# A change to a kernel

A Trainium2 kernel in Tile. Each change is traced through the code before it is run; then its result is given, and at the end why.

## The inputs

From the reference program:

~~~python
D_MODEL = 1024
BATCH = 1
SEQ = 256
DEPTH = 1
RET_HEADS = 4
RET_DV = D_MODEL // RET_HEADS
RET_DK = RET_DV // 2
RET_CHUNK = 128
SC_WIDTH = D_MODEL
CONV_WIDTH = 3
NSA_DH = 64
NSA_HEADS = D_MODEL // NSA_DH
NSA_KV_HEADS = 4
NSA_HPG = NSA_HEADS // NSA_KV_HEADS
CMP_BLOCK = 32
CMP_STRIDE = 16
CMP_HIDDEN = 256
SLC_BLOCK = 64
N_SELECT = 16
WINDOW = 512
Q_CHUNK = 64
D_FF = ((8 * D_MODEL // 3 + 127) // 128) * 128
N_BRANCH = 3
EPS = 1e-6
NEG = -1e30
FORCE = 1e6
RET_QK_W = RET_HEADS * RET_DK
RET_V_W = RET_HEADS * RET_DV
NSA_Q_W = NSA_HEADS * NSA_DH
NSA_KV_W = NSA_KV_HEADS * NSA_DH
IN_SPLITS = (RET_QK_W, RET_QK_W, RET_V_W, RET_V_W, SC_WIDTH, SC_WIDTH, SC_WIDTH,
             NSA_Q_W, 6 * NSA_KV_W, 3 * NSA_HEADS, N_BRANCH * D_MODEL)
IN_WIDTH = sum(IN_SPLITS)
IN_OFFSETS = tuple(np.cumsum(IN_SPLITS)[:-1].tolist())
kernel_name = 'hybrid_retention_shortconv_nsa_block'
_drawn_inputs = setup_inputs
def setup_inputs(seed: int = 0) -> dict:
    key = jax.random.key(seed)
    ks = jax.random.split(key, 17)
    nrm = jax.random.normal
    f32 = jnp.float32
    return {
        'x': nrm(ks[0], (BATCH, SEQ, D_MODEL), f32),
        'attn_norm_w': 1.0 + 0.02 * nrm(ks[1], (DEPTH, D_MODEL), f32),
        'w_in': nrm(ks[2], (DEPTH, D_MODEL, IN_WIDTH), f32) * D_MODEL ** -0.5,
        'ret_norm_w': 1.0 + 0.02 * nrm(ks[3], (DEPTH, RET_V_W), f32),
        'w_ret_out': nrm(ks[4], (DEPTH, RET_V_W, D_MODEL), f32) * RET_V_W ** -0.5,
        'sc_conv_w': nrm(ks[5], (DEPTH, CONV_WIDTH, SC_WIDTH), f32) * CONV_WIDTH ** -0.5,
        'w_sc_out': nrm(ks[6], (DEPTH, SC_WIDTH, D_MODEL), f32) * SC_WIDTH ** -0.5,
        'nsa_cmp_pos': 0.02 * nrm(ks[7], (DEPTH, 2, CMP_BLOCK, NSA_DH), f32),
        'nsa_cmp_w1': nrm(ks[8], (DEPTH, 2, CMP_BLOCK * NSA_DH, CMP_HIDDEN), f32) * (CMP_BLOCK * NSA_DH) ** -0.5,
        'nsa_cmp_w2': nrm(ks[9], (DEPTH, 2, CMP_HIDDEN, NSA_DH), f32) * CMP_HIDDEN ** -0.5,
        'w_nsa_out': nrm(ks[10], (DEPTH, NSA_Q_W, D_MODEL), f32) * NSA_Q_W ** -0.5,
        'w_mix_out': nrm(ks[11], (DEPTH, D_MODEL, D_MODEL), f32) * D_MODEL ** -0.5,
        'ffn_norm_w': 1.0 + 0.02 * nrm(ks[12], (DEPTH, D_MODEL), f32),
        'w_ffn_up': nrm(ks[13], (DEPTH, D_MODEL, 2 * D_FF), f32) * D_MODEL ** -0.5,
        'ffn_conv_w': nrm(ks[14], (DEPTH, CONV_WIDTH, 2 * D_FF), f32) * CONV_WIDTH ** -0.5,
        'w_ffn_down': nrm(ks[15], (DEPTH, D_FF, D_MODEL), f32) * D_FF ** -0.5,
        'final_norm_w': 1.0 + 0.02 * nrm(ks[16], (D_MODEL,), f32),
    }
def setup_inputs(seed=0):
    import zlib
    import numpy as np
    out = dict(_drawn_inputs(seed))
    spreads = {}
    factors = {'ret_norm_w': 8.0, 'nsa_cmp_pos': 39.574, 'ffn_norm_w': 4.457, 'final_norm_w': 8.161}
    for name, (base, spread) in spreads.items():
        noise = np.random.default_rng([zlib.crc32(name.encode()), seed]).standard_normal(out[name].shape)
        drawn = base * np.exp(spread * noise) if base else spread * noise
        out[name] = __import__('jax').numpy.asarray(drawn.astype(out[name].dtype))
    for name, factor in factors.items():
        out[name] = (out[name] * factor).astype(out[name].dtype)
    return out
~~~

## The kernel

This version passes the check below.

~~~python
import math
from contextlib import ExitStack
import numpy as np
import concourse.bass as bass
import concourse.tile as tile
from concourse import mybir
from concourse._compat import with_exitstack
from concourse.masks import make_identity
F32 = mybir.dt.float32
F32R = mybir.dt.float32r
AF = mybir.ActivationFunctionType
OP = mybir.AluOpType
AX = mybir.AxisListType
PSUM = bass.MemoryType.PSUM
S = 256
D = 1024
KB = 8
NEG = -1e30
BIG = 3.0e38
EPS = 1e-6
NF = 22
RQ, RK, RV, RG = 0, 512, 1024, 2048
SB, SC, SX, NQ = 3072, 4096, 5120, 6144
KC, VC, KS, VS, KW, VW = 7168, 7424, 7680, 7936, 8192, 8448
NG, MG = 8704, 8752
CV_ATT, CV_RET, CV_FFN, CV_SC, CV_FC, CV_POS, CV_W2K, CV_W2V = 0, 8, 16, 24, 48, 180, 212, 468
CV_N = 596
CM_Z, CM_T, CM_C0, CM_C1, CM_ANY, CM_BLK, CM_SEL = 0, 128, 384, 400, 416, 418, 422
CM_N = 486
def _schedule():
    p = []
    p += [("kc", 0), ("vc", 0), ("ks", 0), ("kw", 0)]
    p += [("w1", i) for i in range(4)]
    p += [("nq", g) for g in range(4)]
    p += [("scx", j) for j in range(8)] + [("sb", j) for j in range(4)]
    p += [("rq", i) for i in range(2)] + [("rk", i) for i in range(2)]
    p += [("rv", i) for i in range(4)] + [("rg", i) for i in range(4)]
    p += [("mg", i) for i in range(12)]
    p += [("o_sc", i) for i in range(4)] + [("o_nsa", i) for i in range(4)] + [("o_ret", i) for i in range(4)]
    p += [("mix", i) for i in range(4)]
    p += [("up", j) for j in range(NF)] + [("dn", j) for j in range(NF // 2)]
    return p
_ORDER = _schedule()
_INDEX = {k: i for i, k in enumerate(_ORDER)}
@with_exitstack
def kernel_body(
    ctx: ExitStack,
    tc: tile.TileContext,
    xT: bass.AP,
    xt: bass.AP,
    wp: bass.AP,
    wv: bass.AP,
    cv: bass.AP,
    fin: bass.AP,
    cm: bass.AP,
    rc: bass.AP,
    out: bass.AP,
):
    nc = tc.nc
    V, A, T, G = nc.vector, nc.scalar, nc.tensor, nc.gpsimd
    def f32(ap):
        return ap.bitcast(F32)
    def pool(name, **kw):
        return tc.tile_pool(name=name, bufs=1, reuse_waits="tile", **kw)
    keep = ctx.enter_context(pool("keep"))
    wpool = ctx.enter_context(pool("wpool"))
    psum = ctx.enter_context(tc.tile_pool(name="psum", bufs=1, space=PSUM))
    mix_es = ctx.enter_context(ExitStack())
    def bank(tag):
        t = psum.tile([128, 512], F32, tag=tag, name=f"ps_{tag}", bufs=3 if tag == "mm" else 5)
        return t
    ident = keep.tile([128, 128], F32, name="ident")
    cvt = keep.tile([128, CV_N], F32, name="cvt")
    cmt = keep.tile([128, CM_N], F32, name="cmt")
    mhalf = keep.tile([128, 2], F32, name="mhalf")
    rethalf = keep.tile([128, 8], F32, name="rethalf")
    RAWB, SPB = 4, 5
    def ring(p, nb):
        def get():
            return [p.tile([128, 1024], F32R, tag=n, name=n, bufs=nb) for n in ("whi", "wlo")]
        return [get] * nb
    splitters, count = ring(wpool, SPB), [0]
    class Item:
        def __init__(self, srcs, consume, pull=0):
            self.srcs, self.consume, self.pull = srcs, consume, pull
            self.raw, self.parts = [], []
        def load(self):
            for ap, n in self.srcs:
                r = wpool.tile([128, 1024], F32, tag="raw", name="raw", bufs=RAWB)
                nc.sync.dma_start(r[:, :n], ap)
                self.raw.append(r)
        def split(self):
            for (ap, n), r in zip(self.srcs, self.raw):
                hi, lo = splitters[count[0] % len(splitters)]()
                count[0] += 1
                A.copy(hi[:, :n], r[:, :n])
                V.tensor_sub(lo[:, :n], r[:, :n], f32(hi[:, :n]))
                self.parts.append((hi, lo))
    def halves(name, i):
        w = wp[_INDEX[(name, i)]]
        return [(w[:, 0:1024], 1024), (w[:, 1024:2048], 1024)]
    def then(it, f, before=False):
        old = it.consume
        def go(parts):
            if before:
                f()
            old(parts)
            if not before:
                f()
        it.consume = go
        return it
    def piece(name, i, consume, **kw):
        return Item(halves(name, i), consume, **kw)
    def mm(o, l, r, start, stop):
        T.matmul(o, l, r, start=start, stop=stop, skip_group_check=True)
    def mm3(o, l, r, start, stop):
        (lh, ll), (rh, rl) = l, r
        mm(o, lh, rh, start, False)
        mm(o, lh, rl, False, False)
        mm(o, ll, rh, False, stop)
    pending = []
    def later(f):
        pending.append(f)
    def stream(items, gen=None, la=2, ls=1):
        n = len(items)
        for i in range(-la, n):
            if 0 <= i + la < n and not items[i + la].raw:
                items[i + la].load()
            if 0 <= i + ls < n and not items[i + ls].parts:
                items[i + ls].split()
            if i < 0:
                continue
            due = pending[:]
            pending.clear()
            items[i].consume(items[i].parts)
            for f in due:
                f()
            for _ in range(items[i].pull):
                if gen is not None:
                    next(gen, None)
    def f_consume(act, evac, kmajor=False):
        def go(parts):
            ah, al = act() if callable(act) else act
            ps = bank("mm")
            order = [(b, k) for k in range(KB) for b in range(2)] if kmajor else [(b, k) for b in range(2) for k in range(KB)]
            for n, (b, k) in enumerate(order):
                hi, lo = parts[b]
                c = slice(k * 128, (k + 1) * 128)
                o = ps[:, b * 256 : (b + 1) * 256]
                start = n == 0 if kmajor else k == 0
                mm3(o, (hi[:, c], lo[:, c]), (ah[:, k, :], al[:, k, :]), start, k == KB - 1)
            evac(ps)
        return go
    def t_pair(name, i0, act, evac, **kw):
        ah, al = act
        st = {}
        def go(half):
            def run(parts):
                for t in range(2):
                    if half == 0:
                        st[t] = bank("mm")
                    for q, (hi, lo) in enumerate(parts):
                        for kk in range(2):
                            k = half * 4 + q * 2 + kk
                            c = slice(kk * 512, (kk + 1) * 512)
                            a = slice(t * 128, (t + 1) * 128)
                            mm3(st[t], (ah[:, k, a], al[:, k, a]), (hi[:, c], lo[:, c]), k == 0, k == KB - 1)
                    if half == 1:
                        evac(t, st[t])
            return run
        return [piece(name, i0, go(0), **kw), piece(name, i0 + 1, go(1), **kw)]
    yp = mix_es.enter_context(pool("yp"))
    hT = [yp.tile([128, KB, S], F32R, tag=n, name=n) for n in ("hTh", "hTl")]
    M = []
    rstd = yp.tile([128, S], F32, name="rstd")
    ones = yp.tile([128, 128], F32, name="ones")
    xT_s = yp.tile([128, KB, S], F32, tag="ysch", name="xT_s")
    xw = [yp.tile([128, KB, S], F32R, tag=n, name=n) for n in ("ynsah", "ynsal")]
    sq = yp.tile([128, KB, S], F32, tag="yscl", name="sq")
    attn_w = yp.tile([128, KB], F32, name="attn_w")
    nc.scalar.dma_start(attn_w, cv[:, CV_ATT : CV_ATT + KB])
    V.memset(mhalf, -0.5)
    warm = yp.tile([128, 2], F32, name="warm")
    A.activation(warm, mhalf, AF.Exp)
    V.memset(ones, 1.0)
    make_identity(nc, ident)
    def attw(k):
        return attn_w[:, k : k + 1]
    def head_load(c):
        nc.sync.dma_start(xT_s[:, 2 * c : 2 * c + 2, :], xT[:, 2 * c : 2 * c + 2, :])
    def head_chunk(c):
        for k in range(2 * c, 2 * c + 2):
            A.activation(xw[0][:, k, :], xT_s[:, k, :], AF.Copy, scale=attw(k))
            V.scalar_tensor_tensor(
                xw[1][:, k, :], xT_s[:, k, :], attw(k), f32(xw[0][:, k, :]), op0=OP.mult, op1=OP.subtract
            )
    def head_square(c):
        cs = slice(2 * c, 2 * c + 2)
        A.activation(sq[:, cs, :], xT_s[:, cs, :], AF.Square)
    def row_rstd(ps, rs):
        V.tensor_scalar(rs, ps, 1.0 / D, EPS, op0=OP.mult, op1=OP.add)
        G.tensor_tensor(rs, rs, mhalf, op=OP.pow)
    def spread(rs, tmp, dst):
        pb = bank("aux")
        for t in range(2):
            c = slice(t * 128, (t + 1) * 128)
            V.tensor_scalar(tmp[:, c], ident, rs[:, t : t + 1], None, op0=OP.mult)
            mm(pb[:, c], ones, tmp[:, c], True, True)
        V.tensor_copy(dst, pb[:, 0:S])
    rs0 = yp.tile([128, 2], F32, name="rs0")
    def head_rstd():
        ps = bank("aux")
        for t in range(2):
            for k in range(KB):
                mm(ps[:, t : t + 1], sq[:, k, t * 128 : (t + 1) * 128], ones[:, 0:1], k == 0, k == KB - 1)
        row_rstd(ps[:, 0:2], rs0)
        spread(rs0, sq[:, 1, :], rstd)
    def head_h():
        for k in range(KB):
            V.scalar_tensor_tensor(xT_s[:, k, :], xT_s[:, k, :], attw(k), rstd, op0=OP.mult, op1=OP.mult)
            if k % 2 == 1:
                c = slice(k - 1, k + 1)
                A.copy(hT[0][:, c, :], xT_s[:, c, :])
                V.tensor_sub(hT[1][:, c, :], xT_s[:, c, :], f32(hT[0][:, c, :]))
    att_es = ExitStack()
    at = att_es.enter_context(pool("at"))
    kd = [at.tile([128, 4, 528], F32R, name=n) for n in ("kdh", "kdl")]
    vz = at.tile([128, 2, 2, 4, 128], F32R, name="vz")
    vbd = at.tile([128, 4, 4, 128], F32R, name="vbd")
    sg = at.tile([128, 2, 48], F32, name="sg")
    KCOL = {("ks", 1): 0, ("ks", 0): 128, ("kw", 0): 272, ("kw", 1): 400}
    sc_tmp = att_es.enter_context(pool("sc_tmp"))
    cp_es = ExitStack()
    cp = cp_es.enter_context(pool("cp"))
    splitters += [lambda: (lambda z: (z[:, 0, :], z[:, 1, :]))(yp.tile([128, 2, 1024], F32R, tag="m", name="w_m"))]
    blk = {}
    def cmp_raw_evac(kv):
        def evac(ps):
            p4 = ps.rearrange("p (b t) -> p b t", b=2)
            d = cp.tile([128, 4, S], F32, tag="dd", name="dd", bufs=2)
            dv = d.rearrange("p (b two) t -> p b two t", two=2)
            for par in range(2):
                r = slice(par * 64, par * 64 + 64)
                V.tensor_tensor(dv[0:64, :, par, :], p4[r], rstd[r].unsqueeze(1).to_broadcast([64, 2, S]), op=OP.mult)
            nc.scalar.dma_start(d[64:128, :, 0 : S - 1], d[0:64, :, 1:S])
            bb = cp.tile([128, 16, 2, 4, 16], F32R, tag="bb", name="bb", bufs=2)
            G.memset(f32(bb), 0.0)
            pos = cvt[:, CV_POS + 16 * kv : CV_POS + 16 * kv + 16]
            A.copy(bb[:, :, 0, 0, 15], pos)
            V.tensor_sub(bb[:, :, 1, 0, 15], pos, f32(bb[:, :, 0, 0, 15]))
            d5 = d.rearrange("p g (c l two) -> p l g c two", two=2, l=8)
            for i in range(2):
                src = d5[:, :, :, i : i + 15, 0]
                hi, lo = (bb[:, 8 * i : 8 * i + 8, x, :, 0:15] for x in range(2))
                A.copy(hi, src)
                V.tensor_sub(lo, src, f32(hi))
            blk[kv] = bb.rearrange("p l s g c -> p l (s g c)")
        return evac
    def key_evac(name):
        def evac(ps):
            p4 = ps.rearrange("p (b t) -> p b t", b=2)
            for par in range(2):
                r = slice(par * 64, par * 64 + 64)
                o = slice(64 - par * 64, 128 - par * 64)
                kv4 = [k.rearrange("p (b two) t -> p b two t", two=2) for k in kd]
                for t in range(2):
                    c = KCOL[(name, t)]
                    src = p4[r, :, t * 128 : (t + 1) * 128]
                    dst = [k[r, :, par, c : c + 128] for k in kv4]
                    A.copy(dst[0], src)
                    V.tensor_sub(dst[1], src, f32(dst[0]))
                c = min(KCOL[(name, t)] for t in range(2))
                for k in kv4:
                    nc.gpsimd.dma_start(k[o, :, par, c : c + 256], k[r, :, par, c : c + 256])
        return evac
    hid = {}
    def w1_consume(kv, half):
        def go(parts):
            if half == 0:
                hid[kv] = bank("aux")
            ps = hid[kv][:, 0:256]
            for q, (hi, lo) in enumerate(parts):
                for l in range(4):
                    lp = half * 8 + q * 4 + l
                    c = slice(l * 256, (l + 1) * 256)
                    mm(ps, blk[kv][:, lp, :], hi[:, c], lp == 0, False)
                    mm(ps, blk[kv][:, lp, :], lo[:, c], False, lp == 15)
            if half == 1:
                compress_act(kv, ps)
        return go
    def compress_act(kv, ps):
        zr = cp.tile([128, 256], F32, tag="zr", name="zr", bufs=1)
        A.copy(zr, ps)
        later(lambda: compress_gelu(kv, zr))
    def compress_gelu(kv, zr):
        a = math.sqrt(2.0 / math.pi)
        pz = bank("aux")
        z = pz[0:64, 0:256]
        mm(z, cmt[:, CM_SEL : CM_SEL + 64], zr, True, True)
        s1 = cp.tile([64, 256], F32, tag="s1", name="s1", bufs=2)
        A.activation(s1, z, AF.Square)
        V.tensor_scalar(s1, s1, 0.044715, 1.0, op0=OP.mult, op1=OP.add)
        V.tensor_mul(s1, s1, z)
        A.activation(s1, s1, AF.Tanh, scale=a)
        V.scalar_tensor_tensor(s1, s1, 1.0, z, op0=OP.add, op1=OP.mult)
        later(lambda: compress_out(kv, s1))
    def compress_out(kv, th):
        pt = bank("aux")
        for n in range(2):
            T.transpose(pt[:, n * 64 : n * 64 + 64], th[:, n * 128 : (n + 1) * 128], ident[:64, :64])
        ht = cp.tile([128, 2, 64], F32, tag="ht", name="ht", bufs=2)
        A.mul(ht, pt[:, 0:128], 0.5)
        if kv == 0:
            later(lambda: compress_k(ht))
        else:
            hr = cp.tile([128, 2, 4, 8, 16], F32, tag="dd", name="hr", bufs=2)
            hv = ht.rearrange("p n (g o c) -> p n g o c", g=4, o=1)
            for n in range(2):
                V.tensor_copy(hr[:, n], hv[:, n].to_broadcast([128, 4, 8, 16]))
            later(lambda: compress_v(hr))
    def compress_k(ht):
        pk = bank("aux")
        for n in range(2):
            w = cvt[:, CV_W2K + 128 * n : CV_W2K + 128 * n + 128]
            mm(pk[:, 0:64], w, ht[:, n, :], n == 0, n == 1)
        pkv = pk[:, 0:64].rearrange("p (g c) -> p g c", g=4)
        A.copy(kd[0][:, :, 256:272], pkv)
        V.tensor_sub(kd[1][:, :, 256:272], pkv, f32(kd[0][:, :, 256:272]))
    def compress_v(hr):
        pv = bank("aux")
        for g in range(4):
            for n in range(2):
                w = cvt[:, CV_W2V + 64 * n : CV_W2V + 64 * n + 64]
                mm(pv[:, g * 64 : g * 64 + 64], hr[:, n, g].rearrange("p a b -> p (a b)"), w, n == 0, n == 1)
        vf = cp.tile([128, 4, 4, 64], F32, tag="dd", name="vf", bufs=2)
        pv3 = pv[:, 0:256].rearrange("p (g d) -> p g d", g=4)
        for q in range(4):
            V.tensor_scalar(vf[:, :, q, :], pv3, cmt[:, CM_BLK + q : CM_BLK + q + 1], None, op0=OP.mult)
        for g in range(4):
            A.copy(vbd[:, g, :, 0:64], vf[:, g])
            V.tensor_sub(vbd[:, g, :, 64:128], vf[:, g], f32(vbd[:, g, :, 0:64]))
    def vv_evac(t, br, ps):
        rs = rs0[:, t : t + 1]
        pv = ps[:, 0:256].rearrange("p (g d) -> p g d", g=4)
        hi, lo = vz[:, t, br, :, 0:64], vz[:, t, br, :, 64:128]
        A.activation(hi, pv, AF.Copy, scale=rs)
        V.scalar_tensor_tensor(lo, pv, rs, f32(hi), op0=OP.mult, op1=OP.subtract)
    def vv_items():
        st = {}
        def go(ks, off):
            def run(parts):
                if ks[0] == 0:
                    st["a"] = [bank("mm"), bank("mm")]
                    st["w"] = bank("mm")
                for k in ks:
                    hi, lo = parts[k - off]
                    for t in range(2):
                        a = slice(t * 128, (t + 1) * 128)
                        l = (xw[0][:, k, a], xw[1][:, k, a])
                        mm3(st["a"][t][:, 0:304], l, (hi[:, 0:304], lo[:, 0:304]), k == 0, k == 7)
                        mm3(
                            st["w"][:, t * 256 : t * 256 + 256],
                            l,
                            (hi[:, 304:560], lo[:, 304:560]),
                            k == 0 and t == 0,
                            k == 7,
                        )
                if ks[-1] == 7:
                    for t in range(2):
                        vv_evac(t, 0, st["a"][t])
                        A.activation(sg[:, t, :], st["a"][t][:, 256:304], AF.Tanh, scale=rsh[:, t : t + 1])
                        V.tensor_scalar(sg[:, t, :], sg[:, t, :], 1.0, 0.5, op0=OP.add, op1=OP.mult)
                    for t in range(2):
                        vv_evac(t, 1, st["w"][:, t * 256 : t * 256 + 256])
                    cg = sg[:, 0, :].rearrange("p (h b) -> p h b", b=3)[:, :, 0:1]
                    V.tensor_scalar(cg, cg, cmt[:, CM_ANY : CM_ANY + 1], None, op0=OP.mult)
            return run
        res = []
        for ks in ([0], [1], [2, 3], [4, 5], [6, 7]):
            res.append(Item([(wv[:, j, :], 560) for j in ks], go(ks, ks[0])))
        return res
    aw_es = ExitStack()
    qs_t = {}
    sc_prod = {}
    def q_evac(g):
        def evac(ps):
            p4 = ps.rearrange("p (b t) -> p b t", b=2)
            qs = at.tile([128, 2, 2, S], F32R, tag="qs", name="qs", bufs=2)
            for par in range(2):
                r = slice(par * 64, par * 64 + 64)
                o = slice((1 - par) * 64, (1 - par) * 64 + 64)
                A.mul(qs[r, par], p4[r], 0.125)
                V.scalar_tensor_tensor(qs[o, par], p4[r], 0.125, f32(qs[r, par]), op0=OP.mult, op1=OP.subtract)
            qs_t[g] = qs
        return evac
    def soft_step(u, t, pr):
        g, par = u["g"], u["par"]
        tt = slice(t * 128, (t + 1) * 128)
        lw = qs_t[g][:, par, pr, tt]
        p = aw.tile([128, 528 if t else 272], F32, tag=f"P{t}", name=f"P{t}", bufs=4)
        st = aw.tile([128, 3], F32, tag="st", name="st", bufs=6)
        sm = aw.tile([128, 3], F32, tag="sm", name="sm", bufs=6)
        gv = sg.rearrange("p t (g a b r) -> p t g b a r", g=4, a=2, b=2)
        u["P"][(t, pr)] = p
        if t == 0:
            b0 = bank("aux")
            mm(b0[:, 0:272], lw, kd[0][:, g, 128:400], True, False)
            mm(b0[:, 0:272], lw, kd[1][:, g, 128:400], False, True)
            regs = [
                (0, b0[:, 128:144], 128, 16, CM_C0),
                (1, b0[:, 0:128], 0, 128, CM_T),
                (2, b0[:, 144:272], 144, 128, CM_T),
            ]
        else:
            b0, b1 = bank("aux"), bank("aux")
            mm(b0[:, 0:272], lw, kd[0][:, g, 0:272], True, False)
            mm(b0[:, 0:272], lw, kd[1][:, g, 0:272], False, True)
            mm(b1[:, 0:256], lw, kd[0][:, g, 272:528], True, False)
            mm(b1[:, 0:256], lw, kd[1][:, g, 272:528], False, True)
            regs = [
                (0, b0[:, 256:272], 256, 16, CM_C1),
                (1, b0[:, 0:256], 0, 256, CM_T),
                (2, b1[:, 0:256], 272, 256, CM_Z),
            ]
        for r, src, c, n, mk in regs:
            V.tensor_tensor_reduce(
                p[:, c : c + n], src, cmt[:, mk : mk + n], -1.0, BIG, OP.add, OP.min, st[:, r : r + 1]
            )
        for r, src, c, n, mk in regs:
            pp = p[:, c : c + n]
            A.activation(pp, pp, AF.Exp, bias=st[:, r : r + 1], scale=-1.0, accum_out=sm[:, r : r + 1])
        V.reciprocal(sm, sm)
        V.tensor_mul(sm, sm, gv[:, t, g, par, pr, :])
        for r, src, c, n, mk in regs:
            pp, cf = p[:, c : c + n], sm[:, r : r + 1]
            if r == 0:
                h = par + 2 * pr
                o = u["pc"][:, t].rearrange("p (s h c) -> p s h c", s=2, h=4)[:, :, h, :]
                A.activation(o, pp.unsqueeze(1).to_broadcast([128, 2, 16]), AF.Copy, scale=cf)
            elif r == 1:
                A.activation(pp, pp, AF.Copy, scale=cf)
            else:
                V.tensor_scalar(pp, pp, cf, None, op0=OP.mult)
    JOBS = [
        [(0, pr, t, (0 if t == 0 else 128), pr * 256 + t * 128) for pr in range(2) for t in range(2)],
        [(1, pr, t, (144 if t == 0 else 272), pr * 256 + t * 128) for pr in range(2) for t in range(2)],
        [(br, pr, 1, (0 if br == 0 else 400), br * 256 + pr * 128) for br in range(2) for pr in range(2)],
    ]
    def pt_step(u, j):
        pt = bank("aux")
        for br, pr, t, c, dst in JOBS[j]:
            T.transpose(pt[:, dst : dst + 128], u["P"][(t, pr)][:, c : c + 128], ident)
        ph = aw.tile([128, 512], F32R, tag="ph", name="ph", bufs=2)
        pl = aw.tile([128, 512], F32R, tag="pl", name="pl", bufs=2)
        A.copy(ph, pt)
        V.tensor_sub(pl, pt, f32(ph))
        u[j] = (ph, pl)
    def av_step(u, j):
        g = u["g"]
        ph, pl = u.pop(j)
        if j == 0:
            u["og"] = bank("aux")
        og = u["og"]
        if j < 2:
            mm(og, vz[:, 0, j, g, :], ph, j == 0, False)
            mm(og, vz[:, 0, j, g, :], pl, False, False)
        else:
            o = og.rearrange("p (b t) -> p b t", b=2)[:, :, 128:256]
            for br in range(2):
                c = slice(br * 256, br * 256 + 256)
                for x in (ph, pl):
                    mm(o, vz[:, 1, br, g, :], x[:, c].rearrange("p (b t) -> p b t", b=2), False, False)
    def pc_step(u):
        if u["pcT"] is None:
            return
        pt = bank("aux")
        for t in range(2):
            T.transpose(pt[:, t * 128 : (t + 1) * 128], u["pc"][:, t, :], ident)
        ch = u["pcT"]
        A.copy(ch, pt[:, 0:S])
        V.tensor_sub(ch[64:128], pt[64:128, 0:S], f32(ch[64:128]))
    def out_step(u):
        g, par, og = u["g"], u["par"], u["og"]
        og3 = og.rearrange("p (b t) -> p b t", b=2)
        for pr in range(2):
            mm(og3[:, pr, :], vbd[:, g, par + 2 * pr, :], u["pcT"], False, pr == 1)
        low = aw.tile([64, 2, S], F32, tag="low", name="low", bufs=1)
        A.copy(low, og3[64:128])
        V.tensor_add(u["y"][par * 64 : par * 64 + 64], og3[0:64], low)
        if par == 1:
            cs = slice(2 * g, 2 * g + 2)
            A.copy(ynsa[0][:, cs, :], u["y"])
            V.tensor_sub(ynsa[1][:, cs, :], u["y"], f32(ynsa[0][:, cs, :]))
    def attention():
        units = []
        for g in range(4):
            for par in range(2):
                units.append({"g": g, "par": par, "P": {}})
        cur = {}
        for i in range(len(units) + 1):
            u = units[i] if i < len(units) else None
            v = units[i - 1] if i else None
            if u is not None:
                if u["par"] == 0:
                    cur["pc"] = aw.tile([128, 2, 128], F32, tag="pc", name="pc", bufs=2)
                    V.memset(cur["pc"], 0.0)
                    cur["y"] = aw.tile([128, 2, S], F32, tag="y", name="y", bufs=2)
                u["y"] = cur["y"]
                u["pc"] = cur["pc"]
            for k in range(4):
                if u is not None:
                    soft_step(u, k // 2, k % 2)
                if v is not None:
                    if k < 3:
                        pt_step(v, k)
                    if k == 0:
                        v["pcT"] = aw.tile([128, S], F32R, tag="ch", name="ch", bufs=2)
                        pc_step(v)
                    if k:
                        av_step(v, k - 1)
                    if k == 3:
                        out_step(v)
                yield
    def conv3(z, w, o, first_on_act=True):
        A.activation(o, z, AF.Copy, scale=w[2])
        V.scalar_tensor_tensor(o[:, 1:S], z[:, 0 : S - 1], w[1], o[:, 1:S], op0=OP.mult, op1=OP.add)
        V.scalar_tensor_tensor(o[:, 2:S], z[:, 0 : S - 2], w[0], o[:, 2:S], op0=OP.mult, op1=OP.add)
    def scx_evac(j):
        def evac(ps):
            sx = sc_tmp.tile([128, S], F32, tag="sx", name="sx", bufs=1)
            A.copy(sx, ps[:, S : 2 * S])
            V.tensor_mul(sx, ps[:, 0:S], sx)
            u = sc_tmp.tile([128, S], F32, tag="u", name="u", bufs=3)
            conv3(sx, [cvt[:, CV_SC + 8 * i + j : CV_SC + 8 * i + j + 1] for i in range(3)], u)
            sc_prod[j] = u
        return evac
    def sb_evac(i):
        def evac(ps):
            for b in range(2):
                j = 2 * i + b
                u = sc_prod[j]
                V.tensor_mul(u, ps[:, b * S : (b + 1) * S], u)
                A.copy(ysc[0][:, j, :], u)
                V.tensor_sub(ysc[1][:, j, :], u, f32(ysc[0][:, j, :]))
        return evac
    rsh = at.tile([128, 2], F32, name="rsh")
    def scx(j, **kw):
        return piece("scx", j, f_consume(hT, scx_evac(j)), **kw)
    def sbp(j, **kw):
        return piece("sb", j, f_consume(hT, sb_evac(j)), **kw)
    def nqp(g, **kw):
        return piece("nq", g, f_consume(hT, q_evac(g)), **kw)
    def head_rest():
        head_rstd()
        V.tensor_scalar(rsh, rs0, 0.5, None, op0=OP.mult)
    vv = vv_items()
    items = vv + [
        piece("kc", 0, f_consume(xw, cmp_raw_evac(0))),
        then(piece("vc", 0, f_consume(xw, cmp_raw_evac(1))), head_h, before=True),
        piece("ks", 0, f_consume(hT, key_evac("ks"))),
        piece("w1", 0, w1_consume(0, 0)),
        piece("kw", 0, f_consume(hT, key_evac("kw"))),
        piece("w1", 1, w1_consume(0, 1)),
        nqp(0),
        piece("w1", 2, w1_consume(1, 0)),
        scx(0),
        piece("w1", 3, w1_consume(1, 1)),
        scx(1),
    ]
    then(vv[1], head_rest)
    head_load(0)
    vv[0].load()
    head_load(1)
    vv[1].load()
    head_load(2)
    head_load(3)
    nc.sync.dma_start(cvt, cv)
    nc.sync.dma_start(cmt, cm)
    head_chunk(0)
    vv[0].split()
    head_chunk(1)
    vv[1].split()
    for c in range(2, 4):
        head_chunk(c)
    for c in range(4):
        head_square(c)
    V.tensor_scalar(rethalf, cvt[:, CV_RET : CV_RET + 8], 0.5, None, op0=OP.mult)
    stream(items)
    ynsa = [yp.tile([128, KB, S], F32R, tag=n, name=n) for n in ("ynsah", "ynsal")]
    ysc = [yp.tile([128, KB, S], F32R, tag=n, name=n) for n in ("ysch", "yscl")]
    stream([sbp(0), scx(2)])
    assert not pending
    splitters.pop()
    cp_es.close()
    aw = aw_es.enter_context(pool("aw"))
    thg = {}
    def mg_evac(key):
        def evac(ps):
            th = yp.tile([128, 512], F32, tag="thg", name="thg", bufs=6)
            A.activation(th, ps, AF.Tanh, scale=0.5)
            thg[key] = th
        return evac
    def o_evac(key):
        n, j = key
        def evac(ps):
            th = thg[key]
            if not M:
                M.append(yp.tile([128, KB, S], F32, tag="m", name="m"))
            d = M[0][:, 2 * j : 2 * j + 2, :].rearrange("p b t -> p (b t)")
            if n == "o_sc":
                V.scalar_tensor_tensor(d, th, 1.0, ps, op0=OP.add, op1=OP.mult)
                return
            V.scalar_tensor_tensor(th, th, 1.0, ps, op0=OP.add, op1=OP.mult)
            V.tensor_add(d, d, th)
            if n == "o_ret":
                hi, lo = (z[:, 2 * j : 2 * j + 2, :].rearrange("p b t -> p (b t)") for z in mT)
                A.mul(hi, d, 0.5)
                V.scalar_tensor_tensor(lo, d, 0.5, f32(hi), op0=OP.mult, op1=OP.subtract)
        return evac
    GATE = {"o_ret": 0, "o_sc": 1, "o_nsa": 2}
    YY = {"o_sc": ysc, "o_nsa": ynsa}
    def mgp(n, j, **kw):
        return piece("mg", GATE[n] * 4 + j, f_consume(hT, mg_evac((n, j))), **kw)
    def op(n, j, **kw):
        return piece(n, j, f_consume(YY[n], o_evac((n, j))), **kw)
    att = attention()
    items = []
    plan = [("q", 1, 2), ("x", 3, 2), ("b", 1, 1), ("x", 4, 2), ("x", 5, 1), ("q", 2, 2)]
    plan += [("b", 2, 1), ("x", 6, 2), ("x", 7, 1), ("q", 3, 2), ("b", 3, 1)]
    for kind, i, p in plan:
        items.append({"x": scx, "b": sbp, "q": nqp}[kind](i, pull=p))
    for j in range(4):
        items += [mgp("o_sc", j, pull=2), op("o_sc", j, pull=1)]
    for j in range(4):
        items += [mgp("o_nsa", j, pull=2)]
    stream(items, att)
    for _ in att:
        pass
    aw_es.close()
    att_es.close()
    b_es = ExitStack()
    bp = b_es.enter_context(pool("bp"))
    yret = [bp.tile([128, KB, S], F32R, tag=n, name=n) for n in ("yreth", "yretl")]
    YY["o_ret"] = yret
    r_es = ExitStack()
    rp = r_es.enter_context(pool("rp"))
    rct = rp.tile([128, 1536], F32, name="rct")
    nc.scalar.dma_start(rct, rc)
    qk = {n: [rp.tile([128, 4, S], F32R, name=f"{n}{x}") for x in "hl"] for n in ("q", "k")}
    rv = [rp.tile([128, 2, D], F32R, name=f"rv{x}") for x in "hl"]
    gg = {(t, c): rp.tile([128, 512], F32, name=f"gg{t}{c}") for t in range(2) for c in range(2)}
    def rope_evac(n, i):
        def evac(ps):
            p3 = ps.rearrange("p (h t) -> p h t", h=2)
            C = rct[:, 0:S].unsqueeze(1)
            Sn = rct[:, S : 2 * S].unsqueeze(1)
            t1 = rp.tile([128, 2, S], F32, tag="t1", name="t1", bufs=2)
            t2 = rp.tile([128, 2, S], F32, tag="t2", name="t2", bufs=1)
            V.tensor_tensor(t1, p3, C.to_broadcast([128, 2, S]), op=OP.mult)
            for a in range(2):
                o, r = slice(64 * a, 64 * a + 64), slice(64 - 64 * a, 128 - 64 * a)
                V.tensor_tensor(t2[o], p3[r], Sn[o].to_broadcast([64, 2, S]), op=OP.mult)
            V.tensor_add(t1, t1, t2)
            hi, lo = (z[:, 2 * i : 2 * i + 2, :] for z in qk[n])
            A.copy(hi, t1)
            V.tensor_sub(lo, t1, f32(hi))
        return evac
    def rv_evac(c):
        def evac(t, ps):
            hi, lo = (z[:, t, c * 512 : (c + 1) * 512] for z in rv)
            A.copy(hi, ps)
            V.tensor_sub(lo, ps, f32(hi))
        return evac
    def rg_evac(c):
        def evac(t, ps):
            g = gg[(t, c)]
            A.activation(g, ps, AF.Tanh, scale=0.5)
            V.scalar_tensor_tensor(g, g, 1.0, ps, op0=OP.add, op1=OP.mult)
        return evac
    def ret_scores(u):
        h = u["h"]
        (qh, ql), (kh, kl) = [[z[:, h, :] for z in qk[n]] for n in ("q", "k")]
        ps = bank("aux")
        for kt in range(2):
            ks = slice(kt * 128, (kt + 1) * 128)
            o = ps[:, 0:256] if kt == 0 else ps[:, 256:384]
            q = slice(kt * 128, 256)
            mm3(o, (kh[:, ks], kl[:, ks]), (qh[:, q], ql[:, q]), True, True)
        s = rp.tile([128, 384], F32, tag="s", name="s", bufs=1)
        sh = rp.tile([128, 384], F32R, tag="sh", name="sh", bufs=2)
        sl = rp.tile([128, 384], F32R, tag="sl", name="sl", bufs=2)
        dc = rct[:, 512 + 256 * h : 512 + 256 * (h + 1)]
        V.tensor_mul(s[:, 0:256], ps[:, 0:256], dc)
        V.tensor_mul(s[:, 256:384], ps[:, 256:384], dc[:, 0:128])
        A.copy(sh, s)
        V.tensor_sub(sl, s, f32(sh))
        u["s"] = (sh, sl)
    def ret_values(u):
        h = u["h"]
        sh, sl = u["s"]
        vs_ = slice(h * 256, (h + 1) * 256)
        po = bank("aux")
        for t in range(2):
            o = po[:, t * 256 : (t + 1) * 256]
            for kt in range(t + 1):
                c = slice(t * 128, t * 128 + 128) if kt == 0 else slice(256, 384)
                mm3(o, (sh[:, c], sl[:, c]), (rv[0][:, kt, vs_], rv[1][:, kt, vs_]), kt == 0, kt == t)
        bs = rp.tile([128, 2, 6], F32, tag="bs", name="bs", bufs=2)
        mv = rp.tile([128, 2, 2], F32, tag="mv", name="mv", bufs=2)
        rs = rp.tile([128, 2], F32, tag="rs2", name="rs2", bufs=2)
        for t in range(2):
            V.bn_stats(bs[:, t, :], po[:, t * 256 : (t + 1) * 256])
            V.bn_aggr(mv[:, t, :], bs[:, t, :])
        V.tensor_scalar(rs, mv[:, :, 1], EPS, None, op0=OP.add)
        G.tensor_tensor(rs, rs, mhalf, op=OP.pow)
        for t in range(2):
            gt = gg[(t, h // 2)][:, (h % 2) * 256 : (h % 2) * 256 + 256]
            V.scalar_tensor_tensor(
                gt, po[:, t * 256 : (t + 1) * 256], mv[:, t, 0:1], gt, op0=OP.subtract, op1=OP.mult
            )
            A.activation(gt, gt, AF.Copy, scale=rs[:, t : t + 1])
    def ret_out(u):
        h = u["h"]
        pt = bank("aux")
        for t in range(2):
            gt = gg[(t, h // 2)][:, (h % 2) * 256 : (h % 2) * 256 + 256]
            for b in range(2):
                T.transpose(pt[:, b * 256 + t * 128 : b * 256 + t * 128 + 128], gt[:, b * 128 : b * 128 + 128], ident)
        for b in range(2):
            kk = 2 * h + b
            src = pt[:, b * 256 : b * 256 + 256]
            w = rethalf[:, kk : kk + 1]
            A.activation(yret[0][:, kk, :], src, AF.Copy, scale=w)
            V.scalar_tensor_tensor(yret[1][:, kk, :], src, w, f32(yret[0][:, kk, :]), op0=OP.mult, op1=OP.subtract)
    def retention():
        us = [{"h": h} for h in range(4)]
        for i in range(6):
            if i < 4:
                ret_scores(us[i])
            if 1 <= i < 5:
                ret_values(us[i - 1])
            if i >= 2:
                ret_out(us[i - 2])
            yield
    items = [piece("r" + n, i, f_consume(hT, rope_evac(n, i))) for n in "qk" for i in range(2)]
    for c in range(2):
        items += t_pair("rv", 2 * c, hT, rv_evac(c))
    items += t_pair("rg", 0, hT, rg_evac(0))
    p1 = dict(pull=1)
    items += t_pair("rg", 2, hT, rg_evac(1), **p1)
    for j in range(4):
        items += [op("o_nsa", j, **p1)]
    ret = retention()
    stream(items, ret)
    for _ in ret:
        pass
    r_es.close()
    mp = b_es.enter_context(pool("mp"))
    wpool2 = b_es.enter_context(pool("wpool2"))
    splitters += ring(wpool2, 3)
    mT = [yp.tile([128, KB, S], F32R, tag=n, name="mT") for n in ("ysch", "yscl")]
    x2T = mp.tile([128, KB, S], F32, name="x2T")
    nc.scalar.dma_start(x2T, xT)
    x2w = [yp.tile([128, KB, S], F32R, tag=n, name="x2w") for n in ("ynsah", "ynsal")]
    ps_q = []
    sq2 = []
    def half_stat(t, c):
        cc = slice(c * 512, c * 512 + 512)
        q = mp.tile([128, 2], F32, tag=f"ssq{c}", name="ssq", bufs=2)
        A.activation(hn[t][:, cc], x2[t][:, cc], AF.Square, accum_out=q[:, 0:1])
        if c == 0:
            V.tensor_scalar(q[:, 1:2], q[:, 0:1], 1.0 / D, EPS, op0=OP.mult, op1=OP.add)
            ssq[t] = q
        else:
            V.scalar_tensor_tensor(q[:, 1:2], q[:, 0:1], 1.0 / D, ssq[t][:, 1:2], op0=OP.mult, op1=OP.add)
            rs = mp.tile([128, 1], F32, tag="rs", name="rs", bufs=2)
            G.tensor_tensor(rs, q[:, 1:2], mhalf[:, 0:1], op=OP.pow)
            ssq[t] = rs
    ssq = {}
    def ffw(k):
        return cvt[:, CV_FFN + k : CV_FFN + k + 1]
    def mix_evac(j):
        def evac(ps):
            if j == 0:
                ps_q.append(bank("aux"))
                sq2.append(yp.tile([128, KB, S], F32, tag="m", name="sq2"))
            for k in (2 * j, 2 * j + 1):
                c = slice((k % 2) * S, (k % 2) * S + S)
                V.tensor_add(x2T[:, k, :], ps[:, c], x2T[:, k, :])
                A.activation(x2w[0][:, k, :], x2T[:, k, :], AF.Copy, scale=ffw(k))
                V.scalar_tensor_tensor(x2w[1][:, k, :], x2T[:, k, :], ffw(k), f32(x2w[0][:, k, :]), op0=OP.mult, op1=OP.subtract)
            ks = slice(2 * j, 2 * j + 2)
            A.activation(sq2[0][:, ks, :], x2T[:, ks, :], AF.Square)
            V.tensor_add(sq2[0][:, 2 * j, :], sq2[0][:, 2 * j, :], sq2[0][:, 2 * j + 1, :])
            if j:
                V.tensor_add(sq2[0][:, 0, :], sq2[0][:, 0, :], sq2[0][:, 2 * j, :])
        return evac
    def mix_sums():
        for t in range(2):
            mm(ps_q[0][:, t : t + 1], sq2[0][:, 0, t * 128 : (t + 1) * 128], ones[:, 0:1], True, True)
        row_rstd(ps_q[0][:, 0:2], rs0)
        spread(rs0, sq2[0][:, 1, :], rstd)
    items = []
    for j in range(4):
        items += [mgp("o_ret", j), op("o_ret", j)]
    items += [piece("mix", j, f_consume(mT, mix_evac(j), kmajor=j == 0)) for j in range(4)]
    fp = b_es.enter_context(pool("fp"))
    h2 = []
    finb = fp.tile([128, D], F32, name="finb")
    nc.scalar.dma_start(finb, fin.to_broadcast([128, D]))
    x2, hn = [], []
    NX = 4
    def ffn_h():
        h2.extend(yp.tile([128, KB, S], F32R, tag=n, name="h2") for n in ("hTh", "hTl"))
        for c in range(4):
            hf = fp.tile([128, 2, S], F32, tag="hf", name="hf", bufs=1)
            ks = slice(2 * c, 2 * c + 2)
            for b in range(2):
                k = 2 * c + b
                V.scalar_tensor_tensor(hf[:, b, :], x2T[:, k, :], ffw(k), rstd, op0=OP.mult, op1=OP.mult)
            A.copy(h2[0][:, ks, :], hf)
            V.tensor_sub(h2[1][:, ks, :], hf, f32(h2[0][:, ks, :]))
    def token_major():
        x2b = bp.tile([128, 2, D], F32, tag="yreth", name="x2b")
        hnb = bp.tile([128, 2, D], F32, tag="yretl", name="hnb")
        x2.extend(x2b[:, t, :] for t in range(2))
        hn.extend(hnb[:, t, :] for t in range(2))
        for t in range(2):
            for c in range(2):
                pt = bank("mm")
                for b in range(4):
                    T.transpose(pt[:, b * 128 : (b + 1) * 128], x2T[:, 4 * c + b, t * 128 : (t + 1) * 128], ident)
                A.copy(x2[t][:, c * 512 : (c + 1) * 512], pt)
    acts = {}
    def up_evac(j):
        def evac(ps):
            if j == 0:
                mix_sums()
            if j % 2 == 0:
                acts[j // 2] = [fp.tile([128, 2, S], F32R, tag=f"act{x}", name=f"act{x}", bufs=3) for x in "hl"]
            u = fp.tile([128, 2, S], F32, tag="uu", name="uu", bufs=3)
            if j < NX:
                z = fp.tile([128, 2, S], F32, tag="zz", name="zz", bufs=1)
                zf = z.rearrange("p b t -> p (b t)")
                V.tensor_tensor(z, ps.rearrange("p (b t) -> p b t", b=2), rstd.unsqueeze(1).to_broadcast([128, 2, S]), op=OP.mult)
                ps = zf
            for b in range(2):
                ch = j + NF * b
                conv3(
                    ps[:, b * S : (b + 1) * S],
                    [cvt[:, CV_FC + 44 * i + ch : CV_FC + 44 * i + ch + 1] for i in range(3)],
                    u[:, b, :],
                )
            A.activation(u[:, 0, :], u[:, 0, :], AF.Silu)
            V.tensor_mul(u[:, 0, :], u[:, 0, :], u[:, 1, :])
            hi, lo = (z[:, j % 2, :] for z in acts[j // 2])
            A.copy(hi, u[:, 0, :])
            V.tensor_sub(lo, u[:, 0, :], f32(hi))
        return evac
    pd = {}
    def dn_consume(i):
        def go(parts):
            ah, al = acts[i]
            last = i == NF // 2 - 1
            for t in range(2):
                a = slice(t * 128, (t + 1) * 128)
                for c in range(2):
                    if i == 0:
                        pd[(t, c)] = bank("aux")
                    w = slice(c * 512, (c + 1) * 512)
                    for kk, (hi, lo) in enumerate(parts):
                        mm3(
                            pd[(t, c)],
                            (ah[:, kk, a], al[:, kk, a]),
                            (hi[:, w], lo[:, w]),
                            i == 0 and kk == 0,
                            last and kk == 1,
                        )
                    if last:
                        V.tensor_add(x2[t][:, w], pd[(t, c)], x2[t][:, w])
                        half_stat(t, c)
                        V.tensor_mul(x2[t][:, w], x2[t][:, w], finb[:, w])
            if last:
                for t in range(2):
                    finish(t)
        return go
    def finish(t):
        rs = ssq[t]
        c0, c1 = slice(0, 512), slice(512, 1024)
        A.activation(hn[t][:, c0], x2[t][:, c0], AF.Copy, scale=rs)
        nc.sync.dma_start(out[:, t, c0], hn[t][:, c0])
        V.tensor_scalar(hn[t][:, c1], x2[t][:, c1], rs, None, op0=OP.mult)
        nc.scalar.dma_start(out[:, t, c1], hn[t][:, c1])
    for j in range(NF):
        act = x2w if j < NX else lambda: h2
        it = piece("up", j, f_consume(act, up_evac(j), kmajor=j == 0))
        if j == NX - 1:
            then(it, ffn_h, before=True)
        if j == NF - 4:
            then(it, token_major)
        items.append(it)
        if j % 2 == 1 and j >= 3:
            items.append(piece("dn", j // 2 - 1, dn_consume(j // 2 - 1)))
    items.append(piece("dn", NF // 2 - 1, dn_consume(NF // 2 - 1)))
    stream(items)
    b_es.close()
def _consts():
    p = np.arange(128)
    cm = np.zeros((128, CM_N), np.float32)
    cm[:, CM_T : CM_T + 128] = np.where(p[None, :] <= p[:, None], 0.0, NEG)
    c = np.arange(16)
    for t, o in ((0, CM_C0), (1, CM_C1)):
        tok = p[:, None] + 128 * t
        cm[:, o : o + 16] = np.where((16 * c[None, :] + 31 <= tok) & (c[None, :] < 15), 0.0, NEG)
    cm[:, CM_ANY] = p >= 31
    h = (p // 16) % 4
    for q in range(4):
        cm[:, CM_BLK + q] = h == q
    j = np.arange(64)
    cm[:, CM_SEL : CM_SEL + 64] = (p[:, None] % 64 == j[None, :]) * 1.0 + (p[:, None] % 64 == 15) * 1.0
    rc = np.zeros((128, 1536), np.float32)
    theta = 10000.0 ** (-np.linspace(0.0, 1.0, 64, dtype=np.float32))
    pos = np.arange(S).astype(np.float32)
    ang = (pos[None, :] * np.tile(theta, 2).astype(np.float32)[:, None]).astype(np.float32)
    rc[:, 0:S] = np.cos(ang)
    rc[:, S : 2 * S] = np.where(p[:, None] < 64, -1.0, 1.0) * np.sin(ang)
    for hh in range(4):
        lg = np.log1p(-(2.0 ** (-5.0 - hh)))
        rel = np.arange(256)[None, :] - p[:, None]
        rc[:, 512 + 256 * hh : 512 + 256 * (hh + 1)] = np.where(rel >= 0, np.exp(lg * np.maximum(rel, 0)), 0.0) * 128.0**-0.5
    return cm, rc
def _pack(w):
    w_in = w["w_in"][0]
    def fm(src, *cols):
        b = np.stack([src[:, c : c + 128].reshape(KB, 128, 128) for c in cols])
        return b.transpose(2, 0, 1, 3).reshape(128, 2048)
    def tm(src, col, half):
        return src[half * 512 : half * 512 + 512, col : col + 512].reshape(4, 128, 512).transpose(1, 0, 2).reshape(128, 2048)
    single = {"kc": KC, "vc": VC, "ks": KS, "kw": KW}
    tcol = {"rv": RV, "rg": RG}
    fcol = {"rq": RQ, "rk": RK, "nq": NQ, "sb": SB, "mg": MG}
    outs = {"o_sc": "w_sc_out", "o_nsa": "w_nsa_out", "o_ret": "w_ret_out", "mix": "w_mix_out"}
    w1 = w["nsa_cmp_w1"][0].reshape(2, 2, 8, 128, 256)
    up, dn = w["w_ffn_up"][0], w["w_ffn_down"][0]
    wp = np.empty((len(_ORDER), 128, 2048), np.float32)
    for n, (name, i) in enumerate(_ORDER):
        if name in single:
            a = fm(w_in, single[name], single[name] + 128)
        elif name in fcol:
            a = fm(w_in, fcol[name] + 256 * i, fcol[name] + 256 * i + 128)
        elif name == "scx":
            a = fm(w_in, SC + 128 * i, SX + 128 * i)
        elif name == "w1":
            a = w1[i // 2, i % 2].transpose(1, 0, 2).reshape(128, 2048)
        elif name in tcol:
            a = tm(w_in, tcol[name] + 512 * (i // 2), i % 2)
        elif name in outs:
            a = fm(w[outs[name]][0], 256 * i, 256 * i + 128)
        elif name == "up":
            a = fm(up, 128 * i, NF * 128 + 128 * i)
        else:
            a = dn[256 * i : 256 * i + 256].reshape(2, 128, D).transpose(1, 0, 2).reshape(128, 2048)
        wp[n] = a
    wv = np.concatenate([w_in[:, VS : VS + 256], w_in[:, NG : NG + 48], w_in[:, VW : VW + 256]], 1)
    wv = wv.reshape(KB, 128, 560).transpose(1, 0, 2)
    def pk(v):
        return v.reshape(-1, 128).T
    pos = w["nsa_cmp_pos"][0].reshape(2, 16, 2, 64).transpose(2, 3, 0, 1).reshape(128, 32)
    w2 = w["nsa_cmp_w2"][0].reshape(2, 2, 128, 64)
    w2k = np.concatenate([w2[0], w2[0]], -1).transpose(1, 0, 2).reshape(128, 256)
    w2v = w2[1].transpose(1, 0, 2).reshape(128, 128)
    cv = np.concatenate(
        [
            pk(w["attn_norm_w"][0]),
            pk(w["ret_norm_w"][0]),
            pk(w["ffn_norm_w"][0]),
            pk(w["sc_conv_w"][0]),
            pk(w["ffn_conv_w"][0]),
            pos,
            w2k,
            w2v,
        ],
        1,
    )
    x = w["x"][0]
    xT = x.T.reshape(KB, 128, S).transpose(1, 0, 2)
    xt = x.reshape(2, 128, D).transpose(1, 0, 2)
    cm, rc = _consts()
    return {"xT": xT, "xt": xt, "wp": wp, "wv": wv, "cv": cv, "fin": w["final_norm_w"].reshape(1, D), "cm": cm, "rc": rc}
def kernel(**inputs):
    import concourse.bacc as _bacc
    import concourse.tile as _tile
    from concourse import mybir as _mybir
    from concourse.bass_utils import run_bass_kernel_spmd as _run
    nc = _bacc.Bacc("TRN2", target_bir_lowering=False, num_devices=1)
    arrays, args = {}, []
    for name, a in _pack({k: np.asarray(v) for k, v in inputs.items()}).items():
        a = np.ascontiguousarray(a)
        arrays[f"in_{name}_dram"] = a
        args.append(nc.dram_tensor(f"in_{name}_dram", a.shape, _mybir.dt.from_np(a.dtype), kind="ExternalInput").ap())
    args.append(nc.dram_tensor("out_0_dram", (128, 2, D), F32, kind="ExternalOutput").ap())
    with _tile.TileContext(nc) as tc:
        kernel_body(tc, *args)
    r = _run(nc, [arrays], core_ids=[0])
    got = r.results[0]["out_0_dram"]
    return np.ascontiguousarray(np.asarray(got).transpose(1, 0, 2).reshape(1, S, D))
~~~

## The check

Each version is built for the chip and then run in the instruction-level simulator with its race detector on. The run must end, and the outputs must be finite and agree with the reference within bounds. A version can fail by a data race, a semaphore race, a deadlock, NaN or inf, wrong values, a read of memory that it has not written, or a refusal by the build. The simulator fills memory that was never written with NaN and refuses most reads of bytes that still belong to an earlier tile. Tile gives a tile its slot at its first write; tiles of one tag take their slots in the order in which the code first writes them, while other ready work may be reordered; a deadlock over slots is found when the kernel is built.

## Change 1, to the kernel above

~~~diff
--- before.py
+++ after.py
@@ -75,6 +75,7 @@
     mhalf = keep.tile([128, 2], F32, name="mhalf")
     rethalf = keep.tile([128, 8], F32, name="rethalf")
     RAWB, SPB = 4, 5
+    WARM = 8
     def ring(p, nb):
         def get():
             return [p.tile([128, 1024], F32R, tag=n, name=n, bufs=nb) for n in ("whi", "wlo")]
@@ -182,6 +183,9 @@
     V.memset(mhalf, -0.5)
     warm = yp.tile([128, 2], F32, name="warm")
     A.activation(warm, mhalf, AF.Exp)
+    pw = bank("aux")
+    for _ in range(WARM):
+        mm(pw[:, 0:128], ones, ones, True, True)
     V.memset(ones, 1.0)
     make_identity(nc, ident)
     def attw(k):
@@ -567,15 +571,16 @@
         piece("w1", 3, w1_consume(1, 1)),
         scx(1),
     ]
-    then(vv[1], head_rest)
+    then(vv[2], head_rest)
     head_load(0)
     vv[0].load()
     head_load(1)
     vv[1].load()
     head_load(2)
     head_load(3)
-    nc.sync.dma_start(cvt, cv)
-    nc.sync.dma_start(cmt, cm)
+    vv[2].load()
+    nc.scalar.dma_start(cvt, cv)
+    nc.scalar.dma_start(cmt, cm)
     head_chunk(0)
     vv[0].split()
     head_chunk(1)
~~~

### Trace

1. The hunks in order.
 - Hunk 1 adds the constant `WARM = 8`.
 - Hunk 2 takes a PSUM tile `pw = bank("aux")` and issues eight `mm(pw[:, 0:128], ones, ones, True, True)`, placed before `V.memset(ones, 1.0)`. It touches SBUF tile `ones` in `yp` and one of the five "aux" slots.
 - Hunk 3 moves the `head_rest` hook from `vv[1]` to `vv[2]`.
 - Hunk 3 also loads `vv[2]` early ("raw" tag, 4 slots), and moves the `cvt` and `cmt` loads from the sync queue to the scalar queue.

2. Who writes `ones` before the warm matmuls? The tile is made by `ones = yp.tile([128, 128], F32, name="ones")`. Between that line and the loop the code has `nc.scalar.dma_start(attn_w, ...)`, `V.memset(mhalf, -0.5)`, the tile `warm`, and `A.activation(warm, mhalf, AF.Exp)`. None of them names `ones`. The first write of `ones` is `V.memset(ones, 1.0)`, two lines after the loop's end.

3. Could the scheduler place the memset first? Dependencies are tracked by each tile's access history in program order. The matmul reads `ones` first and the memset writes it afterwards, so the recorded edge is write-after-read: the memset waits for the matmuls. Reordering of ready work cannot invert that edge. A tile receives its slot at its first write, and at trip 0 of the loop `ones` has had no write, so the read names a tile without a slot or, if placed, bytes nobody wrote. Trips 0 to 7 all have the same operands and the same state.

4. Might the bytes happen to be valid? `yp` is opened after `keep` and `wpool`, and no pool has closed before it, so its region has no former content. Unwritten memory is NaN in the simulator. The value of `pw` is never read, so numbers would not reach an output, but the read itself is of never-written memory: 128 columns of fp32 on 128 partitions as both operands.

5. Are the operands otherwise legal? `pw[:, 0:128]` is 512 bytes of one 2 KiB bank, fp32 out, both operands fp32 in SBUF. The PSUM page of the Trainium skill limits one matmul output to one bank, and this is met. Each matmul has start True, so it overwrites. Legality of shape is no fault.

6. Does `pw` upset the "aux" slots? Five slots; `pw` is the first, then `head_rstd` takes `ps` and `spread` takes `pb`. `pw` has no later accessor, so it is released after its eighth matmul. A sixth aux tile reuses its slot after that. No cycle.

7. The early load of `vv[2]`. `vv[2]` has `ks = [2, 3]`, thus two sources and two raw tiles. `vv[0]` and `vv[1]` have one each: 1 + 1 + 2 = 4 = `RAWB`. In `stream`, i = -2 meets `items[0].raw` non-empty, and i = 0 finds `items[2].raw` non-empty, so no second load occurs. i = 1 loads `vv[3]`, two more tiles, into slots 0 and 1, whose readers are the splits of `vv[0]` and `vv[1]`, already written before the stream. That closes.

8. The split ring. With `SPB = 5` plus the `w_m` entry the splitters number six. `splitters[count % 6]`: `vv[0]` is 0, `vv[1]` is 1, `vv[2]` is 2 and 3, and `vv[3]` is 4 and 5, the last being `w_m`. The order of splits is unchanged by the hunk.

9. The moved hook. `head_rest` now runs after `vv[2]`'s matmuls, at i = 2. Its results `rs0`, `rsh` and `rstd` are read by `vv_evac` and the `sg` activation at `ks[-1] == 7`, which is `vv[4]`, and `rstd` by `cmp_raw_evac` at item 5. All come after i = 2 in program order. `sq` is written by `head_square` before the stream, and `head_h` reads `rstd` at item 6. This closes.

10. The scalar queue for `cvt` and `cmt`. The first reader of `cvt` is `V.tensor_scalar(rethalf, cvt[:, CV_RET ...])`, after the DMA line; `cmt` is first read in `vv[4]`. The DMA page of the Trainium skill lets ACT issue plain copies as HWDGE. Tile supplies the waits, so the change of queue leaves the data ordered.

11. Weighing. The load, hook and queue edits keep every write before its read. The warm-up loop does not: its first matmul reads `ones` before any instruction has written it, on every schedule, and it sits near the start of the kernel. It is met before any numeric comparison. The NaN product lands only in `pw`, which nobody reads, so NaN in an output is the weaker reading. The forecast is a failure by a read of memory that was never written.

Verdict before the run: it reads memory that it has not written, or goes out of bounds (chance of passing: 2 in 100).

### Result

The version read memory that it had not written, or went out of bounds.

~~~text
RuntimeError: Attempt to read data for sbuf tensor ones_75 (id: 14) accessed memory that's uninitialized
~~~

## Trying a fix

Step 2 found this fault: the `ones_75` of the message is the tile `ones`, which `mm(pw[:, 0:128], ones, ones, True, True)` reads while `V.memset(ones, 1.0)` still stands below the `WARM` loop. The repair must supply that write before the first warm matmul; moving the memset up keeps all eight.

~~~diff
--- before.py
+++ after.py
@@ -184,8 +184,8 @@
     warm = yp.tile([128, 2], F32, name="warm")
     A.activation(warm, mhalf, AF.Exp)
+    V.memset(ones, 1.0)
     pw = bank("aux")
     for _ in range(WARM):
         mm(pw[:, 0:128], ones, ones, True, True)
-    V.memset(ones, 1.0)
     make_identity(nc, ident)
     def attw(k):
~~~

The memset fills all 128 columns of `ones` on 128 partitions, and the matmuls now wait for it. No tile, pool or count is added by the patch. `pw` holds one of five aux slots and has no reader. The four raw tiles loaded early fill `RAWB` exactly, and the splits before `vv[3]` loads free two. A hidden fault in the moved hook or the moved DMAs is the small remaining risk. Chance of passing: 95 in 100.

The patched version passed the check.

The run confirms that writing `ones` above the loop removes the refused read; the patched version was not run on a chip. The patch cures the fault: all eight warm matmuls remain and now follow the memset. It gives up only their freedom to start before that memset. Writing `ones` right after its tile line would do as well. The moved hook, the early load and the moved DMAs passed together, and no run tested one alone.

## Why change 1 failed

The rule is the check's own: a version can fail by a read of memory that it has not written, even where the result is discarded. Tile takes its dependencies from the order of accesses in the code, so in unrolled code like this a write placed below a read cannot feed it. Before the change the first readers of the tile, in `head_rstd` and `spread`, came after its memset.

On a chip the stale operands would give junk only in `pw`, which nothing reads. `ones` is filled after those matmuls and before its real readers. Each later first matmul in an "aux" bank passes `start=True`, which the PSUM page of the Trainium skill describes as overwriting. By the code only the checker objects; not run on a chip.

The trace in hindsight. The forecast was right and the cause is the real one. Step 2 decided it, and step 3 fixed the direction of the edge.

One detail in step 2 is false: "two lines after the loop's end". The memset is the very next line after the loop body.

Step 3 left open whether the tile would lack a slot or hold unwritten bytes. The message settles this: the tensor existed in SBUF and its bytes were uninitialized. The patched version keeps the early `vv[2]` load, the moved `head_rest` and the scalar-queue loads, which supports steps 7 to 10 in the simulator.

To carry over. When a change inserts or moves instructions, warm-up or dummy ones included, check that every byte they read is written above them in the code, even if their result is discarded.
